# A change to a kernel

A Trainium2 kernel in raw Bass. Each change is traced through the code before it is run; then its result is given, and at the end why.

## The inputs

From the reference program:

~~~python
D_MODEL = 1024
BATCH = 1
SEQ = 1024
DEPTH = 2
N_A = DEPTH // 2
N_B = DEPTH - N_A
HEAD_DIM = 64
N_MAIN_HEADS = 12
D_MAIN = N_MAIN_HEADS * HEAD_DIM
N_MEM_HEADS = 4
D_MEMH = N_MEM_HEADS * HEAD_DIM
D_MIX = D_MAIN + D_MEMH
MEM_LEN = 256
D_DECAY_LORA = 64
D_AAA_LORA = 64
D_GATE_LORA = 160
D_SHIFT = 3 * D_MAIN + D_DECAY_LORA + D_AAA_LORA + D_GATE_LORA
D_IN_A = D_SHIFT + D_MEMH
D_IN_B = 2 * D_MAIN + D_MEMH
D_KV = 2 * D_MAIN + N_MAIN_HEADS
D_FF = 256 * (-(-8 * D_MODEL // (3 * 256)))
BLOCK_Q = 128
RMS_EPS = 1e-6
GN_EPS = 64e-5
ATTN_SCALE = HEAD_DIM ** -0.5
NEG_INF = -1e30
kernel_name = "rwkv7_fox_yoco_memory_hybrid"
_drawn_inputs = setup_inputs
def setup_inputs(seed: int = 0) -> dict:
    key = jax.random.key(seed)
    ks = iter(jax.random.split(key, 40))
    f32 = jnp.float32
    def nrm(shape, scale):
        return jax.random.normal(next(ks), shape, f32) * scale
    def gain(shape):
        return 1.0 + nrm(shape, 0.02)
    d = D_MODEL
    return {
        "x": nrm((BATCH, SEQ, d), 1.0),
        "mem": nrm((BATCH, MEM_LEN, d), 1.0),
        "mix_norm": gain((DEPTH, d)),
        "w_out": nrm((DEPTH, D_MIX, d), 0.5 * D_MIX ** -0.5),
        "mem_norm": gain((DEPTH, d)),
        "w_mem_kv": nrm((DEPTH, d, 2 * D_MEMH), d ** -0.5),
        "mem_q_gain": gain((DEPTH, HEAD_DIM)),
        "mem_k_gain": gain((DEPTH, HEAD_DIM)),
        "ffn_norm": gain((DEPTH, d)),
        "w_gate_up": nrm((DEPTH, d, 2 * D_FF), d ** -0.5),
        "w_down": nrm((DEPTH, D_FF, d), 0.5 * D_FF ** -0.5),
        "a_w_in": nrm((N_A, d, D_IN_A), d ** -0.5),
        "a_mu": jax.random.uniform(next(ks), (N_A, D_SHIFT), f32),
        "a_w0": nrm((N_A, D_MAIN), 0.5),
        "a_w_up": nrm((N_A, D_DECAY_LORA, D_MAIN), 0.1),
        "a_a0": nrm((N_A, D_MAIN), 0.5),
        "a_a_up": nrm((N_A, D_AAA_LORA, D_MAIN), 0.5 * D_AAA_LORA ** -0.5),
        "a_g_up": nrm((N_A, D_GATE_LORA, D_MAIN), D_GATE_LORA ** -0.5),
        "a_k_k": 0.85 + nrm((N_A, D_MAIN), 0.05),
        "a_k_a": 1.0 + nrm((N_A, D_MAIN), 0.05),
        "a_r_k": nrm((N_A, N_MAIN_HEADS, HEAD_DIM), 0.1),
        "a_lnx_g": gain((N_A, D_MAIN)),
        "a_lnx_b": nrm((N_A, D_MAIN), 0.02),
        "kv_norm": gain((d,)),
        "w_kv": nrm((d, D_KV), d ** -0.5),
        "b_f": 2.0 + nrm((N_MAIN_HEADS,), 0.5),
        "k_gain": gain((HEAD_DIM,)),
        "b_w_in": nrm((N_B, d, D_IN_B), d ** -0.5),
        "b_q_gain": gain((N_B, HEAD_DIM)),
    }
def setup_inputs(seed=0):
    import zlib
    import numpy as np
    out = dict(_drawn_inputs(seed))
    spreads = {}
    factors = {'mix_norm': 5.516,
     'mem_norm': 27.988,
     'mem_q_gain': 27.265,
     'mem_k_gain': 28.731,
     'ffn_norm': 20.93,
     'a_k_k': 64.0,
     'a_k_a': 3.89,
     'a_lnx_g': 64.0,
     'a_lnx_b': 64.0,
     'kv_norm': 50.464,
     'k_gain': 155.452,
     'b_q_gain': 51.049,
     'a_w0': 2.811,
     'a_w_up': 3.545,
     'b_f': 9.479}
    for name, (base, spread) in spreads.items():
        noise = np.random.default_rng([zlib.crc32(name.encode()), seed]).standard_normal(out[name].shape)
        drawn = base * np.exp(spread * noise) if base else spread * noise
        out[name] = __import__('jax').numpy.asarray(drawn.astype(out[name].dtype))
    for name, factor in factors.items():
        out[name] = (out[name] * factor).astype(out[name].dtype)
    return out
~~~

## The kernel

This version passes the check below. Parts that the changes do not touch are left out, as marked.

~~~python
from contextlib import ExitStack
from collections import namedtuple
import math
import numpy as np
import concourse.bass as bass
from concourse import mybir
ALU = mybir.AluOpType
ACT = mybir.ActivationFunctionType
F32 = mybir.dt.float32
F32R = mybir.dt.float32r
AX_X = mybir.AxisListType.X
P = 128
# ... lines 13 to 20 left out
PAIRS = D_MAIN // P
# ... lines 22 to 28 left out
C = 64
# ... lines 30 to 35 left out
HK = KT // 2
# ... lines 37 to 39 left out
LEVELS = 5
# ... lines 41 to 43 left out
def shape_constants():
    i = np.arange(P)
    r, c = i[:, None], i[None, :]
    same = (r // C) == (c // C)
# ... lines 48 to 67 left out
    place, at = {}, 0
    for k, v in out.items():
        place[k] = (at, at + v.shape[1])
        at += v.shape[1]
    return np.concatenate(list(out.values()), 1), place
class Program:
# ... lines 74 to 87 left out
        self.sums = self.sem("sums")
# ... lines 89 to 113 left out
    def strip(self, w, row0, tiles, col0, cols=P):
# ... lines 115 to 186 left out
        src, tiles, cols, _ = self.strips[s]
# ... lines 188 to 201 left out
        _, tiles, cols, _ = self.strips[s]
# ... lines 203 to 210 left out
        for half in range(2):
# ... lines 212 to 241 left out
        unit, before = self.units[u], self.units[u - 1]
# ... lines 243 to 268 left out
    def plain_gemm(self, pe, u, banks, operand, kind="fm", width=T, before_k=None):
        nc = self.nc
        unit = self.units[u]
        bank = self.ps
        mm = None
        tiles = sum(unit.sizes)
        n = min(width, HALF)
        parts = width // n
        if kind == "fm":
            k = 0
            for b, size in enumerate(unit.sizes):
                j = unit.first + b
                pe.wait_ge(self.w_lo, j + 1)
                for i in range(size):
                    if before_k is not None:
# ... lines 284 to 291 left out
        else:
            pe.wait_ge(self.w_lo, unit.first + 2)
            for t in range(width // P):
                o = bank[:, banks + t // 4, (t % 4) * P:(t % 4 + 1) * P]
                for k in range(tiles):
                    r, i = (unit.first + k // HK) % RING, k % HK
                    for lo in range(2):
                        for w in (self.whi, self.wlo)[:2 - lo]:
                            mm = nc.tensor.matmul(o, operand(lo, k, 0)[:, t * P:(t + 1) * P], w[:, r, i, :],
                                                  start=(k == 0 and lo == 0 and w is self.whi), stop=(k == tiles - 1 and lo == 1))
# ... lines 302 to 305 left out
    def product(self, pe, j, bank, block, start, stop):
        pe.wait_ge(self.w_lo, j + 1)
        r = j % RING
        for k in range(HK):
            for a, w in enumerate((self.whi, self.wlo)):
                for h in (self.bh, self.bl)[:2 - a]:
                    mm = self.nc.tensor.matmul(self.ps[:, bank, :], w[:, r, k, :], h[:, block, k, :],
                                               start=(start and k == 0 and a == 0 and h is self.bh),
# ... lines 314 to 323 left out
            self.ps = ctx.enter_context(nc.psum_tensor("ps", [P, 8, HALF], F32))
# ... lines 325 to 375 left out
    def const(self, name):
        a, b = self.place[name]
# ... lines 378 to 381 left out
        nc, ins, ps = self.nc, self.ins, self.ps
# ... lines 383 to 505 left out
        nc, ps = self.nc, self.ps
# ... lines 507 to 528 left out
        return before if i in (0, 2) else None
    def phase_in_a(self, scope, kept):
        plan, nc = self.a_plan, self.nc
        with ExitStack() as ctx:
# ... lines 533 to 541 left out
            self.first_pair = {name: nc.alloc_semaphore(f"first_{name}") for name in (
                "lora_ready", "gates_ready", "z_mm", "z_act", "a_mm", "a_act", "kk_sq", "kk_sum", "kk_rn", "kk_bc", "kk_used", "cum_done",
# ... lines 544 to 551 left out
    def norm_and_gemm(self, block, name, plan, work, gain):
        nc, ps = self.nc, self.ps
        sq, rms, scaled, evac = (work[n] for n in ("sq", "rms", "scaled", "evac"))
        n, s0 = len(plan), self.first[name]
        has_mem = plan is self.a_plan
# ... lines 557 to 577 left out
        before = lambda i, kind: kinds[:i].count(kind)
# ... lines 579 to 619 left out
        def first_products(pe, i, k):
# ... lines 621 to 634 left out
            elif (i, k) in ((n - 3, 6), (n - 2, 4)):
                p = i - (n - 3)
                if p:
                    pe.wait_ge(f["kk_used"], 2)
                for j in range(2):
                    if not p:
                        pe.wait_ge(f["z_act"], j + 1)
                    mmul(ps[:, 6 + j, :], self.X[HD:P, 6, p * P:(p + 1) * P], lora[HD:P, at_half(j)], start=True, stop=True).then_inc(f["a_mm"], 1)
            elif (i, k) == (n - 2, 0):
                pe.wait_ge(f["kk_rn"], 1)
                for j in range(2):
                    pe.wait_ge(f["a_act"], j + 1)
# ... lines 647 to 652 left out
            elif (i, k) == (n - 1, 0):
                pe.wait_ge(f["rk_done"], 1)
                for j in range(2):
                    pe.wait_ge(f["a_act"], j + 3)
                    mmul(ps[:, 6 + j, :], self.const("pairsum"), tmp[:, at_half(j)], start=True, stop=True).then_inc(f["rk_sum"], 1)
        def first_activations(act, i):
# ... lines 659 to 667 left out
            elif i == n - 4:
                for j in range(2):
                    act.wait_ge(f["z_mm"], j + 1)
                    activate(cum[:, at_half(j)], ps[:, 6 + j, :], ACT.Sigmoid, bias=self.param("a_w0", 0)).then_inc(f["z_act"], 1)
                act.wait_ge(mem_lo, 2)
                for j in range(2):
                    act.wait_ge(f["a_mm"], j + 1)
                    activate(a0[:, at_half(j)], ps[:, 6 + j, :], ACT.Sigmoid, bias=self.param("a_a0", 0)).then_inc(f["a_act"], 1)
            elif i == n - 3:
# ... lines 677 to 682 left out
                act.wait_ge(f["a_act"], 2)
                activate(tmp, a0, ACT.Identity, scale=self.param("a_k_a", 0), bias=self.param("one_minus_k_a", 0)).then_inc(f["rate_done"], 1)
                activate(self.X[:, 6, D_MAIN:D_MAIN + 16], chunks(dec)[:, :, C - 1], ACT.Copy).then_inc(f["decay_kept"], 1)
                for j in range(2):
                    act.wait_ge(f["a_mm"], j + 3)
                    activate(rates[:, 1, at_half(j)], ps[:, 6 + j, :], ACT.Sigmoid, bias=self.param("a_a0", 1)).then_inc(f["a_act"], 1)
# ... lines 689 to 693 left out
        def first_features(dve, link, i):
# ... lines 695 to 699 left out
            elif i == n - 4:
                dve.wait_ge(f["kk_sum"], 2)
                ts(small[:, 0:32], ps[:, 6, 0:32], 1e-24, None, ALU.max).then_inc(sums_least, 1)
                dve.wait_ge(f["z_act"], 2)
                dve.wait_ge(runs_set, 1)
                nc.vector.tensor_tensor_scan(tmp, runs, cum, 0.0, ALU.mult, ALU.add).then_inc(f["cum_done"], 1)
            elif i == n - 3:
                landed(dve, 6)
                for j in range(2):
                    dve.wait_ge(f["kk_bc"], j + 1)
                    stt(out=kk0[:, at_half(j)], in0=k0[:, at_half(j)], scalar=self.param("a_k_k", 0), in1=ps[:, 6 + j, :],
                        op0=ALU.mult, op1=ALU.mult).then_inc(f["kk_used"], 1)
                dve.wait_ge(f["rate_done"], 1)
                dve.wait_ge(f["kk_used"], 2)
# ... lines 714 to 946 left out
    def phase_project(self):
        nc, ps, X, st, bh, bl, tokens = self.nc, self.ps, self.X, self.st, self.bh, self.bl, self.tokens
# ... lines 949 to 961 left out
        two = lambda x: x.rearrange("p (a c) -> p a c", a=2)
# ... lines 963 to 974 left out
        with ExitStack() as ctx:
# ... lines 976 to 1038 left out
            def _(act):
                copy = lambda out, x: nc.scalar.activation(out, x, ACT.Copy)
                def cast_sum(n):
# ... lines 1042 to 1046 left out
                    copy(bh[:, sums_of[n][0], :, :], sums_of[n][1]).then_inc(t_hi, 1)
# ... lines 1048 to 1059 left out
                def snap(p, i, part, bank):
                    copy(out(p, i)[:, part, :], ps[:, bank, :]).then_inc(snapped, 1)
                copy(bh[:, 0:7:6, 1, :], two(X[:, 1, :])).then_inc(self.h_hi, 1)
                copy(bh[:, 1:6:4, 1, :], two(X[:, HK + 1, :])).then_inc(self.h_hi, 1)
# ... lines 1064 to 1092 left out
                for p in range(1, N + 1):
# ... lines 1094 to 1124 left out
                    if p == 1:
                        act.wait_ge(rms_spread, 1)
                        act.wait_ge(t_lo, 4)
                        copy(rms, ps[:, 6:8, :]).then_inc(rms_kept, 1)
# ... lines 1129 to 1134 left out
                    if "vt" in kinds:
                        act.wait_ge(v_turned, values.index(p - 1) + 1)
                        copy(out(p - 1, 1), ps[:, 6:8, :]).then_inc(v_out, 1)
# ... lines 1138 to 1252 left out
            def _(pe):
                mmul = nc.tensor.matmul
                def gate_strip():
                    order = [k for c in FINISHED for k in (c, HK + c)]
                    pe.wait_ge(self.w_lo, self.done(u0))
                    for k in order:
# ... lines 1259 to 1264 left out
                        for a, w in enumerate((self.whi, self.wlo)):
                            for h in (bh, bl)[:2 - a]:
                                for part in range(2):
                                    mm = mmul(ps[:, base(0) + part, :], w[:, r, k % HK, :], h[:, b, k % HK, :][:, part, :],
                                              start=(k == order[0] and a == 0 and h is bh), stop=(k == order[-1] and a == 1))
# ... lines 1270 to 1286 left out
                def head_sum(j):
# ... lines 1288 to 1294 left out
                    for half in range(2):
                        mm = mmul(ps[:, 6 + half, :], self.const("pairsum"), head_work(j)[:, half, :], start=True, stop=True)
# ... lines 1297 to 1342 left out
    def phase_rwkv(self):
        nc, ins, ps = self.nc, self.ins, self.ps
        STEPS = T // 256
        S = PAIRS * STEPS
        NC = T // C
        with ExitStack() as ctx:
# ... lines 1349 to 1361 left out
            runs = sb("runs", [P, T])
# ... lines 1363 to 1372 left out
            MV, TA, TB, MRB, TK, TV, MRK = range(7)
            tok = sb("tok", [P, 3, 4, 7, C])
            xx = sb("xx", [P, 3, 2, 4, C])
            lak, lab = sb("lak", [P, 4, C]), sb("lab", [P, 2, 4, C])
            join = sb("join", [P, LEVELS, 4, C])
            um = sb("um", [P, 4 * C + 16])
            bars = sb("bars", [P, 4, 2, C])
# ... lines 1380 to 1382 left out
            g_mm, g_act, bonus_done = sem("g_mm"), sem("g_act"), sem("bonus_done")
# ... lines 1384 to 1386 left out
            z_mm, z_act, a_mm, a_act = first["z_mm"], first["z_act"], first["a_mm"], first["a_act"]
            kk_sq, kk_sum, kk_rn, kk_bc, kk_used = first["kk_sq"], first["kk_sum"], first["kk_rn"], first["kk_bc"], first["kk_used"]
            cum_done, cum_ready, dec_ready, cum_free = first["cum_done"], first["cum_ready"], first["dec_ready"], first["cum_free"]
            rate_done, rk_done, rk_sum, feat, decay_kept = first["rate_done"], first["rk_done"], first["rk_sum"], first["feat"], first["decay_kept"]
            piece_mm, tok_copied, piece_dve = sem("piece_mm"), sem("tok_copied"), sem("piece_dve")
            join_done, x0, pool_link = sem("join_done"), sem("x0"), sem("pool_link")
            u_done, u_copied, xx_done, xx_added = sem("u_done"), sem("u_copied"), sem("xx_done"), sem("xx_added")
            mv_done, mv_copied, bars_done, bars_copied = sem("mv_done"), sem("mv_copied"), sem("bars_done"), sem("bars_copied")
            gh_done, gh_ready, rbar_done = sem("gh_done"), sem("gh_ready"), sem("rbar_done")
            st_done, st_new = sem("st_done"), sem("st_new")
            y_local, y_done, y_added = sem("y_local"), sem("y_done"), sem("y_added")
            gn_sq, gn_sum, gn_ms, gn_rn = sem("gn_sq"), sem("gn_sum"), sem("gn_ms"), sem("gn_rn")
            gn_bc, gn_scaled, gn_formed, gn_bonus = sem("gn_bc"), sem("gn_scaled"), sem("gn_formed"), sem("gn_bonus")
# ... lines 1400 to 1404 left out
            block = ctx.enter_context(nc.Block())
            ident = self.const("ident")
            half = (slice(0, C), slice(C, P))
            chunks = lambda t: t.rearrange("p (c n) -> p c n", n=C)
            dec_before = dec[:, :, 0:C]
            dec_upto = dec[:, :, 1:C + 1]
# ... lines 1411 to 1416 stand in the diff
                n, level = (s, (l + 1) // 2) if l % 2 else (s - 1, l // 2 + 3)
                return (n, level) if 0 <= n < S else None
            def xx_at(s, l):
                n, level = (s - 1, (l + 5) // 2) if l % 2 else (s, l // 2)
                return (n, level) if 0 <= n < S else None
            every = [(s, l) for s in range(S + 1) for l in range(1, LEVELS + 1)]
            u_count = {u: i + 1 for i, u in enumerate(u_at(s, l) for s, l in every if u_at(s, l))}
            xx_count = {x: i + 1 for i, x in enumerate(xx_at(s, l) for s, l in every if xx_at(s, l))}
            u_list = sorted(u_count, key=u_count.get)
            join_order = [(s + d, level) for s in range(-1, S) for d, level in ((1, 1), (0, 4), (1, 2), (0, 5), (1, 3)) if 0 <= s + d < S]
            join_count = {u: i + 1 for i, u in enumerate(join_order)}
            blocks = [(t, b, h) for t in range(2) for h in range(2) for b in range(2)]
            cols64 = lambda base, i: slice(base + i * C, base + (i + 1) * C)
# ... lines 1430 to 1433 left out
            def _(sp):
                for dst, src in ((up_g0[:], ins["a_g_up"][0][0:P, :]), (up_g1[:], ins["a_g_up"][0][P:160, :])):
                    sp.dma_start(dst, src).then_inc(gates_in, 16)
                for p in range(1, PAIRS):
                    if p >= 2:
# ... lines 1439 to 1442 left out
                        sp.wait_ge(bonus_done, 2 * (p - 1))
# ... lines 1444 to 1457 left out
            def _(pe):
# ... lines 1459 to 1467 left out
                def spread_half(j, bank, roots):
                    for t in range(4):
                        for h in range(2):
                            u = 8 * j + 2 * t + h
                            mm = mmul(ps[half[h], bank, t * P:(t + 1) * P], roots[:, u:u + 1].broadcast_to([P, HD]), ident, start=True, stop=True)
                    return mm
                def decay_product(p, j):
                    if j == 1:
                        pe.wait_ge(z_act, 2 * p + 1)
                    elif p >= 3:
                        pe.wait_ge(gn_scaled, 2 * (p - 2))
                    elif p == 2:
                        pe.wait_ge(g_act, 2)
                    else:
                        pe.wait_ge(bonus_done, 2)
                    side_product(side(j, True), [(up_wa[0:HD, p * P:(p + 1) * P], lora[0:HD, at_half(j)])], z_mm)
                def rate_product(p, j):
                    if j == 0:
                        pe.wait_ge(z_act, 2 * p + 2)
                    else:
                        pe.wait_ge(a_act, 2 * p + 1)
# ... lines 1489 to 1494 left out
                def kk_spread(p, j):
                    pe.wait_ge(kk_rn, p + 1)
                    if j == 1:
                        pe.wait_ge(kk_used, 2 * p + 1)
                    elif p == 1:
                        pe.wait_ge(z_act, 2 * p + 2)
                    else:
                        pe.wait_ge(a_act, 2 * p + 2)
                    spread_half(j, 7, small[:, 1, :] if p >= 2 else self.X[:, 6, D_MAIN + 64:D_MAIN + 80]).then_inc(kk_bc, 1)
                def gate_product(p, j):
# ... lines 1505 to 1507 left out
                    if j == 1 and p + 1 < PAIRS:
                        pe.wait_ge(bonus_done, 2 * (p + 1) + 2)
                    elif j == 1:
                        pe.wait_ge(g_act, 2 * p + 1)
                    elif p + 1 < PAIRS:
                        pe.wait_ge(kk_used, 2 * (p + 1) + 2)
                    else:
                        pe.wait_ge(gn_scaled, 2 * (PAIRS - 2))
                    side_product(side(j, True), [(up_g0[:, cols], gate0[:, at_half(j)]), (up_g1[:, cols], gate1[:, at_half(j)])], g_mm)
                def rk_product(p, j):
                    pe.wait_ge(rk_done, p + 1)
                    if j == 0:
                        pe.wait_ge(g_act, 2 * p - 1)
                    else:
                        pe.wait_ge(bonus_done, 2 * p + 1)
                    side_product(side(j, True), [(self.const("pairsum"), tmp[:, at_half(j)])], rk_sum)
                def norm_sums(p, j):
                    pe.wait_ge(gn_sq, 2 * p + j + 1)
                    mm = head_sums(j, sums)
                    if j == 1:
                        mm.then_inc(gn_sum, 1)
                def norm_spread(p, j):
                    pe.wait_ge(gn_rn, p + 1)
                    last = p == PAIRS - 1
                    if last:
                        pe.wait_ge(gn_scaled, 2 * p)
                    elif j == 1:
                        pe.wait_ge(gn_scaled, 2 * p + 1)
                    else:
                        pe.wait_ge(g_act, 2 * (p + 2))
                    spread_half(j, 6 + j if last else 7, small_gn[:, 1, :]).then_inc(gn_bc, 1)
                def sums_work(s, l):
# ... lines 1540 to 1547 stand in the diff
                        if r in (2, 3) and w >= 2:
                            decay_product(w, r - 2)
                        elif r in (4, 5) and w >= 2:
                            rate_product(w, r - 4)
                        elif r in (5, 6) and w == 1:
                            decay_product(w, r - 5)
                        elif r in (8, 9):
                            kk_spread(w, r - 8)
# ... lines 1556 to 1561 left out
                def piece(n, i):
                    p, q = n // STEPS, n % STEPS
                    f, w3 = p % 2, n % 3
                    if i < 2:
                        if i == 0:
                            pe.wait_ge(piece_dve, 6 * n + 4)
                        if i == 1:
                            if p:
                                pe.wait_ge(v_in, 16 * p)
                        for m, src in enumerate(((turn(p), a[:, f, :]), (key(p), value(p)))[i]):
                            for t in range(2):
                                c = (2 * q + t) * P
                                out = ps[:, 2 + i, (2 * m + t) * P:(2 * m + t + 1) * P]
                                if (i, m) == (1, 1):
                                    mm = mmul(out, src[:, c:c + P], self.const("centre"), start=True, stop=True)
                                else:
                                    mm = nc.tensor.transpose(out, src[:, c:c + P], ident)
                        mm.then_inc(piece_mm, 1)
# ... lines 1580 to 1586 stand in the diff
                            pe.wait_ge(tok_copied, 2 * n + 2)
                        at = lambda t, b: slice(2 * q * P + (2 * t + b) * C, 2 * q * P + (2 * t + b + 1) * C)
                        if i == 2:
                            for t, b, h in blocks:
                                c = at(t, b)
                                mmul(ps[half[1 - b], 2 + h, cols64(0, t)], a[half[h], f, c], turn(p)[half[h], c], start=True, stop=True)
                            for t, b, h in blocks:
                                c = at(t, b)
                                mm = mmul(ps[half[1 - b], 2 + h, cols64(2 * C, t)], turn(p)[half[h], c], a[half[h], f, c], start=True, stop=True)
                        else:
                            for t, b, h in blocks:
                                c = at(t, b)
# ... lines 1599 to 1622 stand in the diff
                            out = ps[half[h], 4 + b, 0:4 * C].rearrange("p (m t c) -> p m t c", m=2, t=2)[:, :, t, :]
                            mmul(out, bars[half[b], u, 1, :], tok[half[b], w3, u, TB:MRB + 1, :], start=True, stop=True)
                        for four in (blocks[:4], blocks[4:]):
                            for t, b, h in four:
                                mmul(ps[half[h], 4 + b, cols64(4 * C, t)], tok[half[b], w3, 2 * t + h, TB, :], bars[half[b], 2 * t + h, 0, :], start=True, stop=False)
                            for t, b, h in four:
                                mmul(ps[half[h], 4 + b, cols64(4 * C, t)], tok[half[b], w3, 2 * t + h, TK, :], tok[half[b], w3, 2 * t + h, TV, :], start=False, stop=True)
                        for four in (blocks[:4], blocks[4:]):
                            for t, b, h in four:
                                mmul(ps[half[h], 4 + b, cols64(6 * C, t)], bars[half[b], 2 * t + h, 0, :], tok[half[b], w3, 2 * t + h, MRB, :], start=True, stop=False)
                            for t, b, h in four:
                                mm = mmul(ps[half[h], 4 + b, cols64(6 * C, t)], tok[half[b], w3, 2 * t + h, TV, :], tok[half[b], w3, 2 * t + h, MRK, :], start=False, stop=True)
                        mm.then_inc(gh_done, 1)
                    elif i == "y":
                        pe.wait_ge(st_new, 4 * o + 3 + p + 1)
                        for c in range(4):
                            for h in range(2):
                                mm = mmul(ps[half[h], 5, cols64(0, c)], state[half[h], p % 2, 4 * q + c, :], rbar[half[h], c * C:(c + 1) * C], start=True, stop=True)
                        mm.then_inc(y_done, 1)
                    else:
                        if i == 0:
                            pe.wait_ge(gh_ready, o + 1)
                            pe.wait_ge(rbar_done, o + 1)
                            pe.wait_ge(y_local, o + 1)
                        pe.wait_ge(st_new, 4 * o + i + p + 1)
# ... lines 1648 to 1664 stand in the diff
                    pe.wait_ge(x0, n + 1)
                    for t, b, h in blocks:
                        u = 2 * t + h
                        if l < LEVELS:
                            mmul(ps[half[1 - b], 0, cols64(0, u)], xx[half[b], n % 3, 1, u, :], um[half[b], cols64(0, u)], start=True, stop=True)
                        mm = mmul(ps[half[b], 1, cols64(0, u)], um[half[b], cols64(0, u)], xx[half[b], n % 3, 1, u, :], start=True, stop=True)
                    mm.then_inc(xx_done, 1)
                for i in (2, 3, 0, 1, 4):
                    piece(0, i)
                pe.wait_ge(bonus_done, 1)
                pe.wait_ge(strip_scaled, 1)
                for s in range(S + 2):
                    for l in range(1, LEVELS + 1):
                        now_xx, now_u = xx_at(s, l), u_at(s, l)
                        if now_xx:
                            inverse_xx(*now_xx)
                        o, n = s - 2, s + 1
                        if o >= 0 and l == 5:
# ... lines 1683 to 1694 stand in the diff
                        if o >= 0 and l >= 3:
                            tail(o, {3: 0, 4: 2, 5: "y"}[l])
                        if n < S and l == 4:
                            piece(n, 1)
                for j in range(2):
                    norm_sums(PAIRS - 1, j)
# ... lines 1701 to 1703 left out
            def _(act):
                copy = lambda out, x: nc.scalar.activation(out, x, ACT.Copy)
                def decay_sigmoid(p, j):
                    act.wait_ge(z_mm, 2 * p + j + 1)
                    act.wait_ge(cum_free, p)
                    nc.scalar.activation(cum[:, at_half(j)], side(j, True), ACT.Sigmoid, bias=self.param("a_w0", p)).then_inc(z_act, 1)
                def rate_sigmoid(p, j):
                    act.wait_ge(piece_mm, 5 * STEPS * (p - 1))
                    act.wait_ge(a_mm, 2 * p + j + 1)
                    nc.scalar.activation(a[:, p % 2, at_half(j)], side(j, True), ACT.Sigmoid, bias=self.param("a_a0", p)).then_inc(a_act, 1)
# ... lines 1714 to 1726 left out
                def key_rate(p):
                    act.wait_ge(dec_ready, p + 1)
                    act.wait_ge(cum_ready, p + 1)
                    act.wait_ge(a_act, 2 * p + 2)
                    nc.scalar.activation(tmp[:], a[:, p % 2, :], ACT.Identity, scale=self.param("a_k_a", p),
                                         bias=self.param("one_minus_k_a", p)).then_inc(rate_done, 1)
                def gate_copy(p, j):
# ... lines 1734 to 1736 left out
                    copy(g[:, p % 2, at_half(j)], side(j, True)).then_inc(g_act, 1)
                def group_square(p, j):
                    act.wait_ge(y_added, STEPS * p + (3, 4)[j])
# ... lines 1740 to 1742 left out
                def group_form(p, j):
                    act.wait_ge(gn_scaled, 2 * p + j + 1)
                    now = y[:, p % 2, at_half(j)]
                    nc.scalar.activation(now, now, ACT.Identity, scale=self.param("a_lnx_g", p), bias=self.param("a_lnx_b", p)).then_inc(gn_formed, 1)
                def keep_decay(p):
# ... lines 1748 to 1750 left out
                    copy(chunk_decay[:, p % 2, :], dec[:, :, C]).then_inc(decay_kept, 1)
                def side_work(s, l):
                    w, r = window(s), place(s, l)
# ... lines 1754 to 1783 left out
                def tokens(n, i):
                    act.wait_ge(piece_mm, 5 * n + i + 3)
                    if n >= 3:
                        act.wait_ge(gh_done, n - 2)
                    copy(tok[:, n % 3, :, (TA, TK)[i]:(TA, TK)[i] + 2, :].rearrange("p u m c -> p m u c"),
# ... lines 1789 to 1795 stand in the diff
                    width = 4 * C
                    if r == 6 and 2 <= w < PAIRS:
                        act.wait_ge(gn_rn, w - 2)
                        width += 16
                    elif r == 16 and 2 <= w <= PAIRS:
                        act.wait_ge(kk_rn, min(w + 1, PAIRS))
                        act.wait_ge(gn_rn, w - 2)
                        width += 16
                    act.wait_ge(u_done, count)
                    if count > 1:
                        act.wait_ge(xx_done, xx_count[u_list[count - 2]])
                    copy(um[:, 0:width], ps[:, 6, 0:width]).then_inc(u_copied, 1)
                tokens(0, 0)
                tokens(0, 1)
                act.wait_ge(strip_scaled, 1)
                nc.scalar.activation(y[:, 1, :], y[:, 0, :], ACT.Copy, scale=self.param("one_minus_mu", strip)).then_inc(strip_kept, 1)
                for s in range(S + 2):
# ... lines 1813 to 1819 stand in the diff
                            act.wait_ge(y_done, s - 2)
                            copy(bars[:].rearrange("p (t h) m c -> p t (h m c)", t=2), ps[:, 4:6, 0:4 * C]).then_inc(bars_copied, 1)
                        if s + 1 < S and l == 4:
                            tokens(s + 1, 0)
                            tokens(s + 1, 1)
                        side_work(s, l)
# ... lines 1826 to 1830 left out
            def _(pool):
# ... lines 1832 to 1835 left out
                def make_join(n, l):
                    if l == 1:
                        pool.wait_ge(piece_dve, 6 * n + 1)
                    if n:
                        pool.wait_ge(u_done, u_count[n - 1, l])
                    nc.gpsimd.tensor_tensor(join[:, l - 1], lab[:, n % 2], mask(f"join{l}", 4), ALU.mult).then_inc(join_done, 1)
                def make_x0(n):
                    pool.wait_ge(piece_dve, 6 * n + 3)
                    eight = xx[:, n % 3].rearrange("p m u c -> p (m u) c")
# ... lines 1845 to 1857 left out
                def group_out(p):
                    pool.wait_ge(gn_bonus, p + 1)
                    pool.wait_ge(g_act, 2 * p + 2)
                    if p == 0:
                        pool.wait_ge(piece_mm, 5 * STEPS)
                        pool.wait_ge(bonus_done, 2)
# ... lines 1864 to 1871 left out
                for s in range(S):
                    p, q = s // STEPS, s % STEPS
                    if s + 1 < S:
# ... lines 1875 to 1880 left out
                    if s + 1 < S:
# ... lines 1882 to 1888 left out
                    if s + 1 < S:
# ... lines 1890 to 1894 left out
            def _(dve):
                link = self.linker(dve, self.vector_link)
                tt, stt, ts = nc.vector.tensor_tensor, nc.vector.scalar_tensor_tensor, nc.vector.tensor_scalar
                def prepare(p, stage, j=0):
                    b = p % 2
                    rp, kp, kkp, ap = read(p), key(p), turn(p), a[:, b, :]
                    if stage == "scan":
                        dve.wait_ge(z_act, 2 * p + 2)
                        dve.wait_ge(rk_sum, 2 * p)
                        nc.vector.tensor_tensor_scan(tmp[:], runs[:], cum[:], 0.0, ALU.mult, ALU.add).then_inc(cum_done, 1)
                    elif stage == "kk":
                        dve.wait_ge(kk_bc, 2 * p + j + 1)
                        dve.wait_ge(k_in, 16 * p)
                        stt(out=kkp[:, at_half(j)], in0=kp[:, at_half(j)], scalar=self.param("a_k_k", p), in1=side(j, True),
                            op0=ALU.mult, op1=ALU.mult).then_inc(kk_used, 1)
                    elif stage == "k":
                        dve.wait_ge(rate_done, p + 1)
                        dve.wait_ge(kk_used, 2 * p + 2)
# ... lines 1913 to 1920 left out
                    elif stage == "bonus":
# ... lines 1922 to 1926 left out
                        tt(bonus[:, p % 3, at_half(j)], value(p)[:, at_half(j)], side(j, p >= 1), ALU.mult).then_inc(bonus_done, 1)
                    elif stage == "b":
                        dve.wait_ge(kk_used, 2 * p + 2)
# ... lines 1930 to 1937 left out
                def group_norm(p, stage, j=0):
# ... lines 1939 to 1942 left out
                    elif stage == "scale":
                        dve.wait_ge(gn_bc, 2 * p + j + 1)
                        tt(yp[:, at_half(j)], yp[:, at_half(j)], side(j, p < PAIRS - 1), ALU.mult).then_inc(gn_scaled, 1)
# ... lines 1946 to 1948 left out
                    elif stage == "out":
                        dve.wait_ge(g_act, 2 * p + 2)
                        tt(self.X[:, p, :], yp, g[:, p % 2, :], ALU.mult).then_inc(pair_done, 1)
                def side_work(s, l):
                    w, r = window(s), place(s, l)
# ... lines 1954 to 1979 left out
                def piece(n, i):
                    w3 = n % 3
                    dve.wait_ge(piece_mm, 5 * n + (i - 1 if i < 4 else 5))
                    first, second = pair_banks(2, 0, 0), pair_banks(2, 0, 1)
                    if i == 2:
                        if n >= 2:
                            dve.wait_ge(join_done, join_count[n - 2, LEVELS])
                        if n >= 3:
                            dve.wait_ge(bars_done, n - 2)
                        tt(by_head(lab[:, n % 2]), first, self.mask_ht("before"), ALU.mult).then_inc(piece_dve, 1)
                        tt(by_head(xx[:, w3, 0]), second, self.mask_ht("pair0"), ALU.mult).then_inc(piece_dve, 1)
                    elif i == 3:
                        if n >= 3:
                            dve.wait_ge(gh_done, n - 2)
                        tt(by_head(xx[:, w3, 1]), first, self.mask_ht("join0"), ALU.mult).then_inc(piece_dve, 1)
                        tt(by_head(tok[:, w3, :, MRB, :]), second, self.mask_ht("upto"), ALU.mult).then_inc(piece_dve, 1)
                    else:
                        dve.wait_ge(mv_done, n)
                        tt(by_head(lak[:]), first, self.mask_ht("before"), ALU.mult).then_inc(piece_dve, 1)
                        tt(by_head(tok[:, w3, :, MRK, :]), second, self.mask_ht("upto"), ALU.mult).then_inc(piece_dve, 1)
                def zero_state(p):
                    nc.vector.memset(state[:, p % 2, 0, :], 0.0).then_inc(st_new, 1)
                def tail(o, i):
                    p, q = o // STEPS, o % STEPS
                    four = lambda x: x.rearrange("p (t b) c -> p b t c", t=2)
                    if i == "gh":
                        dve.wait_ge(gh_done, o + 1)
                        dve.wait_ge(decay_kept, p + 1)
                        tt(four(gmat[:]), pair_banks(4, 0, 0), self.mask_ht("ident64"), ALU.add)
                        decay = kept(p)[:, 4 * q:4 * q + 4].rearrange("p (t b c) -> p b t c", t=2, c=1).broadcast_to([P, 2, 2, C])
                        tt(four(hmat[:]), pair_banks(4, 4 * C, 0), decay, ALU.mult).then_inc(gh_ready, 1)
                    elif i == "rbar":
                        dve.wait_ge(gh_done, o + 1)
                        dve.wait_ge(y_done, o)
                        if p >= 2 and q == 0:
                            dve.wait_ge(pair_done, p - 1)
                        if p == 1 and q == 0:
                            dve.wait_ge(strip_stored, 16)
                        now = read(p)[:, q * 2 * P:(q + 1) * 2 * P].rearrange("p (t b c) -> p b t c", t=2, b=2)
                        tt(rbar[:].rearrange("p (t b c) -> p b t c", t=2, b=2), pair_banks(4, 0, 1), now, ALU.add).then_inc(rbar_done, 1)
                        nc.vector.tensor_copy(y[:, p % 2, q * 2 * P:(q + 1) * 2 * P].rearrange("p (t b c) -> p b t c", t=2, b=2),
                                              pair_banks(4, 4 * C, 1)).then_inc(y_local, 1)
                    elif i == "y":
                        dve.wait_ge(y_done, o + 1)
                        dve.wait_ge(y_local, o + 1)
                        now = y[:, p % 2, q * 2 * P:(q + 1) * 2 * P]
                        tt(now, now, ps[:, 5, 0:4 * C], ALU.add).then_inc(y_added, 1)
                    else:
                        c = 4 * q + i
                        dve.wait_ge(st_done, 4 * o + i + 1)
                        dve.wait_ge(gh_ready, o + 1)
                        dve.wait_ge(st_new, 4 * o + i + p + 1)
                        stt(out=state[:, p % 2, c + 1, :], in0=ps[:, 4, cols64(0, i % 2)], scalar=kept(p)[:, c:c + 1],
                            in1=hmat[:, i, :], op0=ALU.mult, op1=ALU.add).then_inc(st_new, 1)
                piece(0, 2)
                prepare(0, "bonus", 0)
                piece(0, 3)
# ... lines 2037 to 2039 left out
                piece(0, 4)
# ... lines 2041 to 2046 left out
                for s in range(S + 2):
# ... lines 2048 to 2050 left out
                    for l in range(1, LEVELS + 1):
                        x = xx_at(s, l)
                        if x:
                            n, level = x
                            dve.wait_ge(xx_done, xx_count[x])
                            dve.wait_ge(x0, n + 1)
                            dve.wait_ge(xx_added, xx_count[x] - 1)
                            if level < LEVELS:
                                now = xx[:, n % 3].rearrange("p m u c -> p m (u c)")
                                tt(now, now, ps[:, 0:2, 0:4 * C], ALU.add).then_inc(xx_added, 1)
                            else:
                                now = xx[:, n % 3, 1].rearrange("p u c -> p (u c)")
                                tt(now, now, ps[:, 1, 0:4 * C], ALU.add).then_inc(xx_added, 1)
                        if o >= 0 and l == 2:
                            tail(o, "gh")
                            tail(o, "rbar")
                        if o >= 0 and l in (4, 5):
                            tail(o, {4: 1, 5: 3}[l])
                        if s + 1 < S and l == 3:
                            piece(s + 1, 3)
                        side_work(s, l)
                        if s + 1 < S and l in (1, 5):
                            piece(s + 1, {1: 2, 5: 4}[l])
                        if o >= 0 and l >= 3:
                            tail(o, {3: 0, 4: 2, 5: "y"}[l])
# ... lines 2076 to 2081 left out
    def spread(self, cols, slot, tiles=TT):
        nc, ps = self.nc, self.ps
# ... lines 2084 to 2094 left out
        nc, ps = self.nc, self.ps
# ... lines 2096 to 2297 left out
        nc, ps = self.nc, self.ps
# ... lines 2299 to 2434 left out
        nc, ps = self.nc, self.ps
# ... lines 2436 to 2498 left out
    def phase_ffn(self, l, acc, scope, kept_scope):
        nc, ps, X, st = self.nc, self.ps, self.X, self.st
# ... lines 2501 to 2506 left out
        with ExitStack() as ctx:
# ... lines 2508 to 2567 left out
            def _(sp):
# ... lines 2569 to 2589 left out
                def residual(strips, half, semaphore):
                    sp.dma_start(X[:, strips, half], self.x_dram[:, strips, half]).then_inc(semaphore, 16)
# ... lines 2592 to 2653 left out
            def _(act):
                copy = lambda out, x: nc.scalar.activation(out, x, ACT.Copy)
                def cast_sum(n):
# ... lines 2657 to 2659 left out
                    copy(bh[:, sums_of[n][0], :, :], sums_of[n][1]).then_inc(t_hi, 1)
# ... lines 2661 to 2663 left out
                def cast_column(c, b):
# ... lines 2665 to 2671 left out
                    copy(column_hi_at(c, b), column_source(c, b)).then_inc(column_hi, 1)
                for k in range(KT):
# ... lines 2674 to 2680 left out
                    copy(blocks_of(bh, k), two(X[:, k, :])).then_inc(self.h_hi, 1)
# ... lines 2682 to 2688 left out
                copy(gate(0), ps[:, 0:2, :]).then_inc(snapped, 1)
# ... lines 2690 to 2695 left out
                copy(up(0), ps[:, 3:5, :]).then_inc(snapped, 1)
# ... lines 2697 to 2699 left out
                for f in range(1, FT):
                    j, b = first(f), base(f + 1)
                    def ahead(*blocks):
                        for i in blocks:
# ... lines 2704 to 2710 left out
                    copy(gate(f)[:, 0, :], ps[:, b, :]).then_inc(snapped, 1)
# ... lines 2712 to 2715 left out
                    copy(gate(f)[:, 1, :], ps[:, b, :]).then_inc(snapped, 1)
# ... lines 2717 to 2722 left out
                    copy(up(f)[:, 1, :], ps[:, b + 1, :]).then_inc(snapped, 1)
# ... lines 2724 to 2727 left out
                    copy(up(f)[:, 0, :], ps[:, b, :]).then_inc(snapped, 1)
# ... lines 2729 to 2731 left out
                def finished(c, v):
# ... lines 2733 to 2735 left out
                    for k in (c, HK + c):
                        copy(blocks_of(bh, k), two(X[:, k, :])).then_inc(self.h_hi, 1)
# ... lines 2738 to 2772 left out
            def _(dve):
# ... lines 2774 to 2839 left out
                def add_product(v, i):
                    c, half, bank, after = ((0, H1, 0, None), (0, H1, 2, 1), (0, H2, 0, None), (HK, H2, 1, None),
                                            (HK, H2, 0, 4), (0, H2, 1, 3), (HK, H1, 0, None))[i]
                    x = X[:, v % HK + c, half]
# ... lines 2844 to 2920 left out
                for v in range(2, VISITS):
# ... lines 2922 to 2938 left out
                    if c is not None:
                        column_rest(c, 0)
                        column_rest(c, 1)
                    if turn is not None:
# ... lines 2943 to 3048 left out
        nc, ps = self.nc, self.ps
# ... lines 3050 to 3084 left out
def kernel(**inputs):
# ... lines 3086 to 3088 left out
    consts, place = shape_constants()
# ... lines 3090 to 3096 left out
    program.place = place
# ... lines 3098 to 3100 left out
~~~

## The check

Each version is built for the chip and then run in the instruction-level simulator with its race detector on. The run must end, and the outputs must be finite and agree with the reference within bounds. A version can fail by a data race, a semaphore race, a deadlock, NaN or inf, wrong values, a read of memory that it has not written, or a refusal by the build. The simulator fills memory that was never written with NaN and refuses most reads of bytes that still belong to an earlier tile. The race detector takes semaphore waits and drains, with what follows from them, as order. Queue order serves between TensorE's matmuls and transposes, except in the row-tile case below; on another engine it does not order a compute instruction's write after an earlier compute instruction's read, whatever the distance. It also counts as data races, when nothing orders them, two engines on one PSUM bank and 32-partition quadrant, reads included; two matmuls from different row tiles of one tiling mode into one bank and quadrant; and two Pool instructions in which different Q7 cores both read or both write the same 16 partitions, the cores being counted from each operand's start partition. A wait on an engine's compute instruction covers its earlier compute instructions. Most reads of SBUF or PSUM bytes last written under another tensor's name are refused, padding included.

## Change 1, to the kernel above

~~~diff
--- before.py
+++ after.py
@@ -1411,6 +1411,7 @@
             at_half = lambda j: slice(j * HALF, (j + 1) * HALF)
             side = lambda j, alone: ps[:, 7 if alone else 6 + j, :]
             sums = ps[:, 6, 4 * C:4 * C + 16]
+            inner = ps[:, 6, 4 * C:8 * C]
             window = lambda s: s // STEPS + (2 if s % STEPS == 3 else 1)
             place = lambda s, l: (s + 1) % STEPS * LEVELS + l - 1
             def u_at(s, l):
@@ -1540,8 +1541,8 @@
                     w, r = window(s), place(s, l)
                     if r in (5, 6) and 2 <= w < PAIRS:
                         kk_sums(w, r - 5)
-                    elif r in (11, 16) and 2 <= w <= PAIRS:
-                        norm_sums(w - 2, (r - 11) // 5)
+                    elif r in (15, 16) and 2 <= w <= PAIRS:
+                        norm_sums(w - 2, r - 15)
                 def side_work(s, l):
                     w, r = window(s), place(s, l)
                     if w < PAIRS:
@@ -1580,7 +1581,7 @@
                     elif i < 5:
                         if i == 2:
                             pe.wait_ge(feat, p + 1)
-                            pe.wait_ge(mv_copied, n)
+                            pe.wait_ge(piece_dve, 6 * n)
                         elif i == 3:
                             pe.wait_ge(piece_dve, 6 * n + 2)
                         else:
@@ -1599,24 +1600,9 @@
                                 out = ps[half[b], 2 + h, 0:4 * C].rearrange("p (m t c) -> p m t c", m=2, t=2)[:, :, t, :]
                                 mm = mmul(out, (a[:, f, :], key(p))[i - 3][half[h], c], turn_and_read(p)[half[h], :, c], start=True, stop=True)
                         mm.then_inc(piece_mm, 1)
-                    else:
-                        pe.wait_ge(piece_dve, 6 * n + 6)
-                        for t, b, h in blocks:
-                            u = 2 * t + h
-                            mm = mmul(ps[half[b], 2, cols64(0, u)], lak[half[b], u, :], tok[half[b], w3, u, TV, :], start=True, stop=True)
-                        mm.then_inc(mv_done, 1)
                 def tail(o, i):
                     p, q, w3 = o // STEPS, o % STEPS, o % 3
-                    if i == "bars":
-                        pe.wait_ge(xx_added, xx_count[o, LEVELS])
-                        pe.wait_ge(mv_copied, o + 1)
-                        pe.wait_ge(y_added, o)
-                        for t, b, h in blocks:
-                            u = 2 * t + h
-                            mm = mmul(ps[half[b], 4 + t, h * 2 * C:(h + 1) * 2 * C], xx[half[b], o % 3, 1, u, :],
-                                      tok[half[b], w3, u, MV:TA + 1, :].rearrange("p a c -> p (a c)"), start=True, stop=True)
-                        mm.then_inc(bars_done, 1)
-                    elif i == "gh":
+                    if i == "gh":
                         pe.wait_ge(bars_copied, o + 1)
                         for t, b, h in blocks:
                             u = 2 * t + h
@@ -1648,17 +1634,49 @@
                         for h in range(2):
                             mm = mmul(ps[half[h], 4, cols64(0, i % 2)], gmat[half[h], i, :], state[half[h], p % 2, 4 * q + i, :], start=True, stop=True)
                         mm.then_inc(st_done, 1)
-                def inverse_u(n, l):
+                def u_waits(n, l):
                     pe.wait_ge(u_copied, u_count[n, l] - 1)
                     pe.wait_ge(join_done, join_count[n, l])
                     if l == 1:
                         pe.wait_ge(x0, n + 1)
                     else:
                         pe.wait_ge(xx_added, xx_count[n, l - 1])
-                    for t, b, h in blocks:
-                        u = 2 * t + h
-                        mm = mmul(ps[half[b], 6, cols64(0, u)], join[half[1 - b], l - 1, u, :], xx[half[1 - b], n % 3, 0, u, :], start=True, stop=True)
-                    mm.then_inc(u_done, 1)
+                def u_block(n, l, t, b, h):
+                    u = 2 * t + h
+                    return mmul(ps[half[b], 6, cols64(0, u)], join[half[1 - b], l - 1, u, :], xx[half[1 - b], n % 3, 0, u, :], start=True, stop=True)
+                def bars_waits(o):
+                    pe.wait_ge(xx_added, xx_count[o, LEVELS])
+                    pe.wait_ge(mv_copied, o + 1)
+                    pe.wait_ge(y_added, o)
+                def bars_block(o, t, b, h):
+                    u = 2 * t + h
+                    return mmul(ps[half[b], 4 + t, h * 2 * C:(h + 1) * 2 * C], xx[half[b], o % 3, 1, u, :],
+                                tok[half[b], o % 3, u, MV:TA + 1, :].rearrange("p a c -> p (a c)"), start=True, stop=True)
+                def inner_waits(n):
+                    pe.wait_ge(piece_dve, 6 * n + 6)
+                def inner_block(n, t, b, h):
+                    u = 2 * t + h
+                    return mmul(inner[half[b], cols64(0, u)], lak[half[b], u, :], tok[half[b], n % 3, u, TV, :], start=True, stop=True)
+                def inverse_u(now, o, n):
+                    if now:
+                        u_waits(*now)
+                    if o is not None:
+                        bars_waits(o)
+                    if n is not None:
+                        inner_waits(n)
+                    for at in blocks:
+                        if now:
+                            u_last = u_block(*now, *at)
+                        if o is not None:
+                            bars_last = bars_block(o, *at)
+                        if n is not None:
+                            inner_last = inner_block(n, *at)
+                    if now:
+                        u_last.then_inc(u_done, 1)
+                    if o is not None:
+                        bars_last.then_inc(bars_done, 1)
+                    if n is not None:
+                        inner_last.then_inc(mv_done, 1)
                 def inverse_xx(n, l):
                     pe.wait_ge(u_copied, u_count[n, l])
                     pe.wait_ge(xx_added, xx_count[n, l] - 1)
@@ -1683,12 +1701,11 @@
                             tail(o, 3)
                         if now_u:
                             pe.wait_ge(u_copied, u_count[now_u] - 1)
+                            pe.wait_ge(mv_copied, min(s, S) if l <= 3 else min(s + 1, S))
                             sums_work(s, l)
-                            inverse_u(*now_u)
-                        if l == 1 and s < S:
-                            piece(s, 5)
-                        if o >= 0 and l in (1, 2, 4):
-                            tail(o, {1: "bars", 2: "gh", 4: 1}[l])
+                        inverse_u(now_u, o if o >= 0 and l == 1 else None, s if l == 3 and s < S else None)
+                        if o >= 0 and l in (2, 4):
+                            tail(o, {2: "gh", 4: 1}[l])
                         side_work(s, l)
                         if n < S and l in (1, 2, 4, 5):
                             piece(n, {1: 2, 2: 3, 4: 0, 5: 4}[l])
@@ -1789,7 +1806,7 @@
                          ps[:, 2 + i, :].rearrange("p (m u c) -> p m u c", m=2, u=4)).then_inc(tok_copied, 1)
                 def mv_copy(n):
                     act.wait_ge(mv_done, n + 1)
-                    copy(tok[:, n % 3, :, MV, :], ps[:, 2, 0:4 * C].rearrange("p (u c) -> p u c", c=C)).then_inc(mv_copied, 1)
+                    copy(tok[:, n % 3, :, MV, :], inner.rearrange("p (u c) -> p u c", c=C)).then_inc(mv_copied, 1)
                 def u_copy(s, l):
                     count = u_count[u_at(s, l)]
                     w, r = window(s), place(s, l)
@@ -1813,7 +1830,7 @@
                     for l in range(1, LEVELS + 1):
                         if u_at(s, l):
                             u_copy(s, l)
-                        if l == 1 and s < S:
+                        if l == 3 and s < S:
                             mv_copy(s)
                         if s >= 2 and l == 1:
                             act.wait_ge(bars_done, s - 1)
~~~

### Trace

1. The hunks in order.
 - `inner = ps[:, 6, 4 * C:8 * C]`: bank 6, columns 256 to 511. `sums` is bank 6, columns 256 to 271.
 - `sums_work`: `norm_sums` j=0 moves from r=11 to r=15; j=1 stays at r=16.
 - PE `piece(n, 2)`: the wait `mv_copied >= n` becomes `piece_dve >= 6 * n` (banks 2 and 3).
 - `piece(n, 5)` (bank 2) and `tail(o, "bars")` (banks 4 and 5) leave their functions.
 - New `u_waits/u_block`, `bars_waits/bars_block`, `inner_waits/inner_block`, and an `inverse_u(now, o, n)` that interleaves them block by block; semaphores `u_done`, `bars_done`, `mv_done`.
 - PE main loop: a new `mv_copied` wait before `sums_work`; bars join at l=1, inner at l=3.
 - ACT `mv_copy` reads `inner`, and moves from l=1 to l=3.

2. Sums against `inner`. `place(s,l) = (s+1)%4*5 + l-1`, with STEPS = 4 and S = 24. r=15 and r=16 are s%4==2 at l=1 and l=2; r=5 and r=6 are s%4==0 at l=1 and l=2. The widened copy `width += 16` runs at r=6 and r=16, l=2. Does `inner` at l=3 destroy sums before they are copied? The old r=11 was s%4==1, l=2, so the l=3 inner product of that step would have overwritten them; r=15 avoids it. With both halves at l=1 and l=2 and the copy at l=2, the columns survive. At l=1 the ACT copy takes only 256 columns and disturbs nothing. Closed by the new r values. `head_sums` and the square buffer are left out, so the longer life of the j=0 squares cannot be checked further.

3. `mv_copied` counts. `mv_copy(s)` raises it to s+1 at l=3. PE waits `min(s, S) if l <= 3 else min(s + 1, S)`. At s=0, l=1 and 3 it waits for 0; l=4 has no `now_u`, since n would be -1; l=5 waits for 1, which ACT supplies at l=3. Middle trip s=10: l=1 to 3 wait for 10, l=4 and 5 for 11. Last: s=24, l=2 and l=4 wait for 24, which exists. No cycle: ACT's mv copy at l=3 needs only `mv_done`, already issued by PE. The final `norm_sums(PAIRS - 1, j)` follows the wait for 24.

4. Bank 2 reuse. `piece(n,2)` writes banks 2 and 3 after `piece_dve >= 6*n`. The last readers are DVE `piece(n-1,4)`, whose two increments bring `piece_dve` to 6n. Bank 2 no longer holds the mv product, so the old wait is unneeded. Closed by that wait.

5. `lak` and the MV slot. `inner_waits(n)` waits for 6n+6, reached by DVE `piece(n,4)` at step n-1, l=5, so `lak` and the MRK part are written. `lak` is rewritten by `piece(n+1,4)` after `dve.wait_ge(mv_done, n)` with its own n, that is after mv of n. `bars` of o at s=o+2, l=1 waits `mv_copied >= o+1`, supplied at step o, l=3. `mv_copy(n)` rewrites slot n%3; the earlier reader, bars of n-3, was issued at s=n-1, before `inner(n)` on PE, and `mv_done` covers it. Closed.

6. Bars interleaved with u at l=1. Bars write banks 4 and 5 from `xx[half[b]]` to `half[b]`; u writes bank 6. Different banks, and within banks 4 and 5 each output half comes from its own row half. `bars_done` is attached to the last bars block. The bars conditions are the old ones. Closed.

7. Inner interleaved with u at l=3, first trip s=0: `now = (0, 2)`, `n = 0`. First block of `blocks` is t=0, b=0, h=0.
 - `mmul(ps[half[b], 6, cols64(0, u)], join[half[1 - b], ...], xx[half[1 - b], ...])`: contraction partitions 64 to 127, output partitions 0 to 63, bank 6, columns 0 to 63. Row tile 64.
 - `mmul(inner[half[b], cols64(0, u)], lak[half[b], u, :], tok[half[b], ...])`: contraction partitions 0 to 63, output partitions 0 to 63, bank 6, columns 256 to 319. Row tile 0.
 Both have K = 64 and M = 64, so one tiling mode. Are they ordered by anything but the queue? The waits of both stand ahead of the loop; between consecutive calls there is none. The Trainium skill's PSUM page states that different row tiles may not access one PSUM bank at the same time and that software must synchronise them; bank and quadrant is what collides, so disjoint columns do not help. Two such matmuls with a neighbouring issue position run concurrently, and the check excludes queue order across row tiles. This is a conflict at every pair: block b=1 likewise, with row tile 0 for u and row tile 64 for inner, both into partitions 64 to 127.

8. Could the surviving structure already mix row tiles so? In `inverse_xx`, bank 0 has `half[1 - b]` from `half[b]` and bank 1 has `half[b]` from `half[b]`: each bank and half has a single row tile. The old mv product in bank 2 was separated by `piece_dve` and `mv_copied` waits from other products there. The bank 6 sharing is therefore new in kind.

9. A second question at the same place: what does ACT read after `u_done`? `u_last.then_inc(u_done, 1)` is on the last u block, t=1, b=1, h=1, and that trip's `inner_block` is issued after it, writing bank 6, partitions 64 to 127. ACT `u_copy(0, 3)` waits `u_done`, and `xx_done` for `u_list[count - 2]`, which at s=0 is (0, 1); its product `xx_at(0,2)` was issued at l=2, earlier. Then it runs `copy(um[:, 0:width], ps[:, 6, 0:width])` over all 128 partitions of bank 6. ACT awaits `mv_done` only in the later `mv_copy`. So the final inner matmul and this ACT read are unordered in one bank and in quadrants 2 and 3. The Trainium skill says two different engines there collide whether or not their columns overlap. It recurs at each s from 0 to 23.

10. Operand legality: inner uses 64-row operands starting at partitions 0 or 64 in SBUF and F32 outputs of 64 columns inside one bank. `inner[half[b], cols64(0, u)]` indexes a 2-D view. ACT reads PSUM, which is allowed. No allocation changes, so no space question. The accumulation starts and stops per matmul; every `start=True` clears bits only, and nothing accumulates across these blocks, so values alone would not suffer.

11. Weighing: the counts, the slots and the sums columns close, and no deadlock appears. Steps 7 and 9 remain, both in the first trip at s=0, l=3, both independent of schedule in the order relation. The row-tile conflict of step 7 is met first, the ACT read of step 9 just after. The forecast is a failure by an unordered PSUM bank 6 access, a data race.

Verdict before the run: it fails with a data race (chance of passing: 4 in 100).

### Result

The version failed with a data race.

~~~text
PsumBankConflict: PSUM bank conflict (core 0): PE WRITE(ps) and the earlier PE WRITE(ps) both use PSUM bank 6, partitions 0-31, and nothing orders them: the earlier instruction is PE instruction #1632 and engine PE is only synchronized with PE instructions through #1622. PSUM collision: two Tensor Engine matmuls from different row tiles (stationary operands at SBUF partitions 64 and 0, tiling mode 64x64) write the same PSUM bank quadrant (partitions 0-63 and 0-63) without ordering. The PE array runs different row tiles of one tiling mode concurrently; on trn2 this is NRT error 1004 (PSUM_COLLISION) at 4 or more fp32 columns per matmul and silently wrong sums at 1-2 columns.
Prior Instruction I-2867 :  PE Matmult wait:S[rwkv_piece_dve]>=6 out=[dt.float32@ps_set+3072:[[4096, 64], [1, 64]]] in=[dt.float32@xx_set+98304:[[1536, 64], [1, 64]], dt.float32@join_set+82176:[[1280, 64], [1, 64]]] start_tensor_calc=True stop_tensor_calc=True tile_size=(64, 64) tile_position=(64, 0) 
Current Instruction I-2868 :  PE Matmult out=[dt.float32@ps_set+3328:[[4096, 64], [1, 64]]] in=[dt.float32@tok_set+320:[[5376, 64], [1, 64]], dt.float32@lak_set:[[256, 64], [1, 64]]] start_tensor_calc=True stop_tensor_calc=True tile_size=(64, 64) tile_position=(0, 0) 
~~~

## Trying a fix

Steps 7 and 9 found it. I-2867 is u's first block (row tile 64), I-2868 `inner`'s (row tile 0); offsets 3072 and 3328 are bank 6, columns 0 and 256. `inner` needs a bank idle beside u: bank 0 at l=5, with waits at its reuse.

~~~diff
--- before.py
+++ after.py
@@ -1412,5 +1412,5 @@
             side = lambda j, alone: ps[:, 7 if alone else 6 + j, :]
             sums = ps[:, 6, 4 * C:4 * C + 16]
-            inner = ps[:, 6, 4 * C:8 * C]
+            inner = ps[:, 0, 4 * C:8 * C]
             window = lambda s: s // STEPS + (2 if s % STEPS == 3 else 1)
             place = lambda s, l: (s + 1) % STEPS * LEVELS + l - 1
@@ -1696,4 +1696,5 @@
                         now_xx, now_u = xx_at(s, l), u_at(s, l)
                         if now_xx:
+                            pe.wait_ge(mv_copied, s)
                             inverse_xx(*now_xx)
                         o, n = s - 2, s + 1
@@ -1702,7 +1703,6 @@
                         if now_u:
                             pe.wait_ge(u_copied, u_count[now_u] - 1)
-                            pe.wait_ge(mv_copied, min(s, S) if l <= 3 else min(s + 1, S))
                             sums_work(s, l)
-                        inverse_u(now_u, o if o >= 0 and l == 1 else None, s if l == 3 and s < S else None)
+                        inverse_u(now_u, o if o >= 0 and l == 1 else None, s if l == 5 and s < S else None)
                         if o >= 0 and l in (2, 4):
                             tail(o, {2: "gh", 4: 1}[l])
@@ -1831,5 +1831,5 @@
                         if u_at(s, l):
                             u_copy(s, l)
-                        if l == 3 and s < S:
+                        if l == 5 and s < S:
                             mv_copy(s)
                         if s >= 2 and l == 1:
~~~

At l=5 `inverse_xx` writes bank 1 alone, and u of (s, 3) already waits for the l=4 `xx_added`, so bank 0 has been read. The next step's `inverse_xx` waits for `mv_copied` at s, which `mv_copy(s - 1)` supplies directly after the `u_copy` already required; at s=24 the count is 24. `lak` keeps its `mv_done` wait. The remaining risk is the later `norm_sums`, whose square buffer is left out. A pass is likely. Chance of passing: 85 in 100.

The patched version passed the check.

The run confirms that the bank conflict is gone; the patched version was not run on a chip. The patch cures the fault and keeps `inner` interleaved with `u`. It gives up the place at l=3, and each step's first `inverse_xx` now waits for the preceding `mv_copy`. "Steps 7 and 9 found it" is too wide: the message is step 7's, and step 9 names a separate access. The r=15 line was not tested alone.

## Why change 1 failed

The deciding rule is that queue order does not hold across row tiles of one tiling mode in one bank and quadrant. The check states it, and the Trainium skill's PSUM page gives the hardware side. Before the change the mv product went to bank 2, behind `pe.wait_ge(piece_dve, 6 * n + 6)`. A chip would be harmed: the skill page measured error 1004 for such writes at 4 or more fp32 columns, and these have 64.

The trace in hindsight. The forecast was right, and by the right cause: step 7 decided it.

One slip: step 5's "reached by DVE `piece(n,4)` at step n-1, l=5" fails for n=0, where `piece(0, 4)` runs before the loop; the conclusion stands.

Step 9's second fault, the ACT read of bank 6 after `u_done` while the last `inner_block` may still write partitions 64 to 127, follows from the printed code. The first run stopped earlier, so no run showed it. The patched version lacks it, since `inner` left bank 6.

Step 2 left the life of the j=0 squares open on left-out lines. The patched version keeps r=15 and passed, so the check found no fault there.

To carry over. When two matmul groups are interleaved block by block, compare for each pair the partitions of the stationary operands with the PSUM bank and quadrants written: different row tiles of one tiling mode into one bank and quadrant must be ordered by more than the queue, whatever the columns. Check also that the semaphore on one group does not release a reader on another engine of that bank and quadrant while the other group still writes there.
